# Two-layer trunk of spatial gating, retention and feed-forward blocks

A Trainium2 kernel in Tile, and a series of changes to it. Each change is traced through the code, then its result is given.

The kernel keeps the residual in `X` and runs a gated spatial block, a retention block and two feed-forward blocks, with every large product split into high and low float32r parts and summed in PSUM by `three`. `seven` forms a product of two-by-two blocks with seven block products; `project_t` and `project_n` do plain projections. `jobs` is a list in which each job names weight steps (fetch, sum, high, low) that run a fixed number of weighted jobs ahead of its matmuls, while `Chain` spreads operand preparation over later jobs. After a norm, `ready` writes `xs` and queues `turn_late`, which transposes one chunk of 128 tokens into `xn` and copies it to `XR` when `late_one` is called. Tile orders the engines and DMAs; most tiles share the 38 slots of tag `g` in `gen`, and PSUM has the four tiles `ps0` to `ps3` that `PS` and `done` hand round.

## The inputs

The reference program's inputs, by name, type and shape:

~~~text
x: float32 [1, 512, 1024]
positions: int32 [1, 512]
mix_norm_g: float32 [2, 1024]
ffn_norm_g: float32 [2, 1024]
final_norm_g: float32 [1024]
sgu_w_in: float32 [1, 1024, 2048]
sgu_w_s: float32 [1, 8, 128, 128]
sgu_b_s: float32 [1, 8, 128]
sgu_ln_g: float32 [1, 1024]
sgu_ln_b: float32 [1, 1024]
sgu_w_out: float32 [1, 1024, 1024]
ret_w_in: float32 [1, 1024, 6144]
ret_gn_g: float32 [1, 2048]
ret_w_out: float32 [1, 2048, 1024]
ffn_w_gu: float32 [2, 1024, 5632]
ffn_w_down: float32 [2, 2816, 1024]
~~~

## The kernel

This version passes the check below. Parts that the changes do not touch are left out, as marked.

~~~python
from contextlib import ExitStack
import concourse.bass as bass
import concourse.tile as tile
from concourse import mybir
from concourse.masks import make_identity
from concourse._compat import with_exitstack
F32 = mybir.dt.float32
F32R = mybir.dt.float32r
I32 = mybir.dt.int32
AF = mybir.ActivationFunctionType
ALU = mybir.AluOpType
PSUM = bass.MemoryType.PSUM
P = 128
T = 512
D = 1024
NC = T // P
KD = D // P
FF = 2816
KF = FF // P
HEADS = 4
GROUPS = 8
WAKE = 5
PREP = 5
FETCH = 8
ADD = 8
STEP = 3
LOAD = 3
HIGH = 6
SUM = 7
N_GEN = 38
N_TMP = 5
L6 = 0
L4 = 0
VO = (0,1)
EPS = 1e-6
INV2PI = 0.15915494309189535
TWOPI = 6.283185307179586
def inv2pi_parts():
    parts, rest, bit = [], INV2PI_EXACT, 14
    for _ in range(5):
        whole = rest >> (EXACT_BITS - bit)
        parts.append(float(whole) * 2.0 ** -bit)
        rest -= whole << (EXACT_BITS - bit)
        bit += 12
    return parts
EXACT_BITS = 96
INV2PI_EXACT = 0x28BE60DB9391054A7F09D5F4
class Job:
    def __init__(self, run, steps=(), work=True):
        self.run, self.steps, self.work = run, list(steps), work
class Chain:
    going = []
    def __init__(self, *steps):
        self.steps = list(steps)
        self.step()
        Chain.going.append(self)
    def step(self):
        if self.steps:
            self.steps.pop(0)()
    def finish(self):
        while self.steps:
            self.step()
    @staticmethod
    def all_step():
        going, Chain.going = Chain.going, []
        for c in going:
            c.step()
        Chain.going = [c for c in going + Chain.going if c.steps]
def pipeline(jobs):
    weighted = [j for j in jobs if j.steps]
    leads = sorted({n for j in weighted for n, _ in j.steps})
# ... lines 72 to 86 left out
def trunk(ctx, tc, x, positions, mix_g, ffn_g, fin_g, sgu_w_in, sgu_w_s, sgu_b_s, sgu_ln_g, sgu_ln_b,
          sgu_w_out, ret_w_in, ret_gn_g, ret_w_out, ffn_w_gu, ffn_w_down, invf, decay, out):
    nc = tc.nc
    const = ctx.enter_context(tc.tile_pool(name="const", bufs=1))
    xpool = ctx.enter_context(tc.tile_pool(name="xpool", bufs=1))
    gen = ctx.enter_context(tc.tile_pool(name="gen", bufs=N_GEN))
    xp = ctx.enter_context(tc.tile_pool(name="xp", bufs=2))
    tmp = ctx.enter_context(tc.tile_pool(name="tmp", bufs=N_TMP))
    small = ctx.enter_context(tc.tile_pool(name="small", bufs=2))
    psp = ctx.enter_context(tc.tile_pool(name="psp", bufs=1, space=PSUM))
    W2 = 2 * T
    H = T // 2
    def G(name, dtype=F32, shape=(P, 2, T)):
        return gen.tile(list(shape), dtype, tag="g", name=name)
    def XT(name, shape=(P, KD, T)):
        return xp.tile(list(shape), F32R, tag="x", name=name)
    def TMP(name):
        return tmp.tile([P, T], F32, tag="t", name=name)
    ps_free = [0, 1, 2, 3]
    ps_held = []
    def PS(name, shape=(P, 2, T)):
        s = ps_free.pop(0)
        t = psp.tile(list(shape), F32, tag=f"ps{s}", name=name)
        ps_held.append((t, s))
        return t
    def done(*tiles):
        for t in tiles:
            i = next(i for i, (u, _) in enumerate(ps_held) if u is t)
            ps_free.append(ps_held.pop(i)[1])
    def f32(t):
        return t.bitcast(F32)
    jobs = []
    def then(fn, work=False):
        jobs.append(Job(fn, work=work))
    late = []
    def late_one():
        if late:
            late.pop(0)()
    ident = const.tile([P, P], F32, name="ident")
    make_identity(nc, ident)
    ones = const.tile([P, P], F32, name="ones")
    nc.gpsimd.memset(ones, 1.0)
    eps = const.tile([P, 1], F32, name="eps")
    nc.gpsimd.memset(eps, EPS)
    onesr = const.tile([P, P], F32R, name="onesr")
    nc.vector.tensor_copy(onesr, ones)
    nc.scalar.activation(const.tile([P, 1], F32, name="first"), ones[:, 0:1], AF.Gelu_apprx_tanh)
# ... lines 134 to 138 left out
    def load_rows(queue, name, *srcs):
        n = sum(w.shape[0] * w.shape[1] for w in srcs) // P
        rows_in[name] = const.tile([n, P], F32, name=f"{name}_rows")
        r = 0
        for w in srcs:
            k = w.shape[0] * w.shape[1] // P
            queue.dma_start(rows_in[name][r:r + k], w.rearrange("l (m p) -> (l m) p", p=P))
            r += k
    def rows_to_cols(name):
        n = rows_in[name].shape[0]
        ps = PS(f"{name}_ps")
        nc.tensor.transpose(ps[:, 0, 0:n], rows_in[name], ident[0:n, 0:n])
        cols = const.tile([P, n], F32, name=f"{name}_cols")
        nc.vector.tensor_copy(cols, ps[:, 0, 0:n])
        done(ps)
        return lambda m: cols[:, m:m + 1]
    def fetch_tile(name, w, k0, nk, slices):
        wr = G(f"wr_{name}")
        c = 0
        for c0, n in slices:
            src = w[k0 * P:(k0 + nk) * P, c0:c0 + n].rearrange("(a p) n -> p a n", p=P)
            nc.sync.dma_start(wr[:, 0:nk, c:c + n], src)
            c += n
        return wr
    def halves(src, name, nk=2, cols=None):
        wh, wl = G(f"wh_{name}", F32R), G(f"wl_{name}", F32R)
        h, l, s = wh[:, 0:nk, :], wl[:, 0:nk, :], src[:, 0:nk, :]
        def high():
            if cols is None:
                nc.scalar.activation(h, s, AF.Copy)
            else:
                for a in range(nk):
                    nc.scalar.activation(h[:, a, :], s[:, a, :], AF.Copy, scale=cols[a])
        def low():
            if cols is None:
                nc.vector.tensor_tensor(l, s, f32(h), ALU.subtract)
            else:
                for a in range(nk):
                    nc.vector.scalar_tensor_tensor(l[:, a, :], s[:, a, :], cols[a], f32(h[:, a, :]), ALU.mult, ALU.subtract)
        return (wh, wl), high, low
    class Weights:
        def __init__(self, name, w, k0, slices, col_of=None):
            self.name, self.w, self.k0, self.slices = name, w, k0, slices
            self.cols = None if col_of is None else [col_of(k0 + a) for a in range(2)]
        def fetch(self):
            self.raw = fetch_tile(self.name, self.w, self.k0, 2, self.slices)
        def high(self):
            (self.h, self.l), high, self.low = halves(self.raw, self.name, 2, self.cols)
            high()
        def job(self, run):
            return Job(run, [(FETCH, self.fetch), (HIGH, self.high), (PREP, lambda: self.low())])
    def three(o, ah, al, bh, bl, start, stop):
        nc.tensor.matmul(o, ah, bh, start=start, stop=False, skip_group_check=True)
        nc.tensor.matmul(o, ah, bl, start=False, stop=False, skip_group_check=True)
        nc.tensor.matmul(o, al, bh, start=False, stop=stop, skip_group_check=True)
    xn = {}
    X = xpool.tile([P, NC, D], F32, name="X")
    def project_t(name, w, slices, evac, col_of=None, halves=False, mid=None):
        ws = [Weights(f"{name}_{kp}", w, 2 * kp, slices, col_of) for kp in range(KD // 2)]
        ps = []
        def run(kp, t0, t1):
            if not ps:
                ps.extend(PS(f"ps_{name}_{i}") for i in range(2))
            for m in range(4):
                o = ps[m // 2][:, m % 2, t0:t1]
                for a in range(2):
                    k = 2 * kp + a
                    sl = slice(m * P, (m + 1) * P)
                    first = k == 0 and (t1 == T)
                    three(o, ws[kp].h[:, a, sl], ws[kp].l[:, a, sl], xn["h"][:, k, t0:t1], xn["l"][:, k, t0:t1],
                          first, k == KD - 1)
        for kp in range(KD // 2):
            if halves:
                jobs.append(ws[kp].job(lambda kp=kp: run(kp, H, T)))
                if kp in (0, 2):
                    then(late_one)
            else:
                jobs.append(ws[kp].job(lambda kp=kp: run(kp, 0, T)))
            if mid and kp in mid:
                then(mid[kp])
        rest = []
        if halves:
            for kp in range(KD // 2):
                rest.append(Job(lambda kp=kp: run(kp, 0, H)))
                if mid and ("h", kp) in mid:
                    rest.append(Job(mid["h", kp], work=False))
        rest.append(Job(lambda: (evac(ps), done(*ps)), work=False))
        if not halves:
            jobs.extend(rest)
        return rest
    def project_n(name, w, slices, evac, col_of=None):
        ws = [Weights(f"{name}_{kp}", w, 2 * kp, slices, col_of) for kp in range(KD // 2)]
        ps = []
        def run(kp):
            if not ps:
                ps.extend(PS(f"ps_{name}_{i}") for i in range(2))
            for c in range(NC):
                natural_step(ps[c // 2][:, c % 2, :], c, kp, (ws[kp].h, ws[kp].l))
        for kp in range(KD // 2):
            jobs.append(ws[kp].job(lambda kp=kp: run(kp)))
        then(lambda: (evac(ps), done(*ps)))
    def natural_step(o, c, kp, w):
        wh, wl = w
        for a in range(2):
            k = 2 * kp + a
            sl = slice(c * P, (c + 1) * P)
            three(o, xn["h"][:, k, sl], xn["l"][:, k, sl], wh[:, a, :], wl[:, a, :], k == 0, k == KD - 1)
    ORDER = ("P1", "P7", "P6", "Q4", "P5", "P2", "P3")
    LATER = ("P1", "P7", "P6", "P2", "P5", "Q4", "P3")
    BLOCKS = {"P1": ("11",), "P7": ("22", "12"), "P6": ("22", "12", "11"), "Q4": ("22", "12", "11", "21"),
              "P5": ("12", "11"), "P2": ("21",), "P3": ("22",)}
    FROM = {"P6": "P7", "Q4": "P6"}
    def seven(name, w, groups, c1, c2, A, evac, mid=None, look=3, turned=False, order=ORDER, dma=(), onto=(),
              between=()):
        later = {"P6": L6, "Q4": L4} if "P6" in onto else {}
        steps = [(g, s, min(2, len(up) - s)) for g, (up, low) in enumerate(groups) for s in range(0, len(up), 2)]
        chain = {"P1": "X", "P7": "Y", "P6": "X", "Q4": "Y", "P5": "X", "P2": "Z", "P3": "X"}
        asks = [(p, g) for p in order for g in range(len(groups))]
        raw = {}
        parts = {}
        acc = {}
        def source(b, g, s, nk):
            k0 = groups[g][int(b[0]) - 1][s]
            c0 = (c1, c2)[int(b[1]) - 1]
            return w[k0 * P:(k0 + nk) * P, c0:c0 + T].rearrange("(a p) n -> p a n", p=P)
        def load(p, b, g, s, nk):
            raw[p, b, g, s] = G(f"wr_{name}_{p}{b}_{g}_{s}")
            nc.sync.dma_start(raw[p, b, g, s][:, 0:nk, :], source(b, g, s, nk))
        def add(p, b, g, s, nk):
            nc.gpsimd.dma_start(raw[p, 0, g, s][:, 0:nk, :], source(b, g, s, nk), accum_op=ALU.add)
        def fetch(p, g, s, nk):
            bs = BLOCKS[p]
            def first():
                load(p, bs[0], g, s, nk)
                raw[p, 0, g, s] = raw[p, bs[0], g, s]
            def second(b):
                return lambda: load(p, b, g, s, nk)
            if p in dma:
                n = len(bs) - 1
                return [(ADD + STEP * (n - 1) + LOAD, first)] + [
                    (ADD + STEP * (n - 1 - i), lambda b=b: add(p, b, g, s, nk)) for i, b in enumerate(bs[1:])]
            if p in FROM:
                return [(FETCH, second("21"))] if p == "Q4" and p not in onto else []
            if p == "P5":
                return [(FETCH, first)]
            return [(FETCH, first)] + [(FETCH, second(b)) for b in bs[1:]]
        def prepare(p, g, s, nk):
            lows = {}
            def plus(a, b):
                a, b = raw[a][:, 0:nk, :], raw[b][:, 0:nk, :]
                nc.vector.tensor_tensor(a, a, b, ALU.add)
            def total():
                if p in FROM:
                    raw[p, 0, g, s] = raw[FROM[p], 0, g, s]
                if p == "P7":
                    plus((p, 0, g, s), (p, "12", g, s))
                elif p == "P5":
                    plus((p, 0, g, s), ("P1", "11", g, s))
                elif p == "P6" and p not in onto:
                    plus((p, 0, g, s), ("P1", "11", g, s))
                elif p == "Q4" and p not in onto:
                    plus((p, 0, g, s), (p, "21", g, s))
            def high():
                parts[p, g, s], high_, lows[0] = halves(raw[p, 0, g, s], f"{name}_{p}_{g}_{s}", nk)
                high_()
            def low():
                lows[0]()
                for q in onto:
                    if FROM[q] == p:
                        add(p, BLOCKS[q][-1], g, s, nk)
            return ([] if p in dma else [(SUM, total)]) + [(HIGH, high), (PREP, low)]
# ... lines 310 to 312 left out
        def matmuls(p, g, s, nk, c):
# ... lines 314 to 316 left out
            cs = slice(c * P, (c + 1) * P)
            first = p in opens and (g, s) == steps[0][0:2]
            last = p in closes and (g, s, nk) == steps[-1]
            if not turned:
                for a in range(nk):
                    three(o[:, c, :], ah[:, s + a, cs], al[:, s + a, cs], wh[:, a, :], wl[:, a, :],
                          first and a == 0, last and a == nk - 1)
                return
            for m in (2 * c, 2 * c + 1):
                ms = slice(m * P, (m + 1) * P)
                for a in range(nk):
                    three(o[:, m, :], wh[:, a, ms], wl[:, a, ms], ah[:, s + a, :], al[:, s + a, :],
                          first and a == 0 and m == 2 * c, last and a == nk - 1)
        def run(i):
            p, (g, s, nk) = order[i // len(steps)], steps[i % len(steps)]
            if p in opens and i % len(steps) == 0:
                acc[chain[p]] = PS(f"{chain[p]}_{name}", (P, 4, H) if turned else (P, 2, T))
            if s == 0:
                j = asks.index((p, g))
                for q in asks[j:j + look]:
                    A(*q, ask=True)
            n = i % len(steps)
            if p != order[-1]:
                for c in range(2):
                    matmuls(p, g, s, nk, c)
                if n == len(steps) - 1:
                    evac(p, acc, None)
                    if p in closes:
                        done(acc[chain[p]])
            elif n < len(steps) - 2:
                for c in range(2):
                    matmuls(p, g, s, nk, c)
            elif n == len(steps) - 1:
                for c in range(2):
                    for st_ in steps[-2:]:
                        matmuls(p, *st_, c)
                    evac(p, acc, c)
                done(acc["X"])
            if mid and (p, n) in mid:
                mid[p, n]()
        for i in range(len(order) * len(steps)):
            p, st_ = order[i // len(steps)], steps[i % len(steps)]
            jobs.append(Job(lambda i=i: run(i), [(n - later.get(p, 0), step) for n, step in fetch(p, *st_) + prepare(p, *st_)]))
            if p == order[0] and i % len(steps) == len(steps) - 1:
                jobs.extend(between)
    def rows(k0, n):
        return [(list(range(k0, k0 + n // 2)), list(range(k0 + n // 2, k0 + n)))]
    def combos(name, quarter, sizes):
        made = {}
        sums = {}
        def new(n, g, dtype=F32):
            return G(f"{name}_{n}_{g}", dtype, (P, 4, H))[:, 0:sizes[g], :]
        def summed(n, g, a, b, op, dst=None):
            sums[n, g] = new(n, g) if dst is None else sums[dst, g]
            nc.vector.tensor_tensor(sums[n, g], a, b, op)
        def A(p, g, ask=False):
            if (p, g) not in made:
                sign = -1.0 if p in ("P5", "P3") else 1.0
                h, l = new(f"{p}h", g, F32R), new(f"{p}l", g, F32R)
                def src():
                    if p in ("P1", "Q4", "P2"):
                        return quarter(g, *{"P1": (0, 0), "Q4": (1, 1), "P2": (0, 1)}[p])
                    return sums[{"P7": "S3", "P6": "S2", "P5": "S1", "P3": "S2"}[p], g]
                def total():
                    if p == "P7":
                        summed("S3", g, quarter(g, 0, 0), quarter(g, 1, 0), ALU.subtract)
                    elif p == "P6":
                        summed("S1", g, quarter(g, 1, 0), quarter(g, 1, 1), ALU.subtract)
                        summed("S2", g, sums["S1", g], quarter(g, 0, 0), ALU.subtract)
                    elif p == "P3":
                        summed("S4", g, sums["S2", g], quarter(g, 0, 1), ALU.add, "S2")
                def high():
                    nc.scalar.activation(h, src(), AF.Copy, scale=sign)
                def low():
                    if sign == 1.0:
                        nc.vector.tensor_tensor(l, src(), f32(h), ALU.subtract)
                    else:
                        nc.vector.scalar_tensor_tensor(l, src(), sign, f32(h), ALU.mult, ALU.subtract)
                made[p, g] = Chain(*([total] if p in ("P7", "P6", "P3") else []), high, low), (h, l)
            chain, hl = made[p, g]
            if not ask:
                chain.finish()
            return hl
        return A
    def into_x(name, w, groups, A, ready=None, mid=None, look=3, halves=(0, 1)):
        norm = chunk_norm(name, ready) if ready else None
        def plus(i, j, ps, op, cs=(0, 1)):
            c0 = 2 * halves[i]
            q = X[:, c0 + cs[0]:c0 + cs[-1] + 1, j * T:(j + 1) * T]
            nc.vector.tensor_tensor(q, q, ps[:, cs[0]:cs[-1] + 1, :], op)
        def evac(p, acc, c):
            if p == "P1":
                t, q = G(f"s1_{name}"), X[:, 2 * halves[0]:2 * halves[0] + 2, 0:T]
# ... lines 410 to 442 left out
        else:
            seven(name, w, groups, 0, T, A, evac, mid, look, order=LATER, dma=("P7", "P5"), onto=("Q4",))
    def last_rows(name, w, raws, ready, mid=None):
        where = [(r, a) for r, (get, ks) in enumerate(raws) for a in range(len(ks))]
        tiles = [k for get, ks in raws for k in ks]
# ... lines 448 to 459 left out
        ws = {(kp, j): Weights(f"{name}_{kp}_{j}", w, tiles[2 * kp], ((j * T, T),), None)
              for kp in range(kt // 2) for j in range(2)}
        def step(kp, j, c):
            if c not in ps:
                ps[c] = PS(f"ps_{name}_{c}")
# ... lines 465 to 479 left out
        def chunk(c, kps, js):
            for j in js:
                for kp in kps:
                    step(kp, j, c)
# ... lines 484 to 492 left out
        def start(kp, j):
            left(where[2 * kp][0], 1)
            step(kp, j, 3)
            left(where[2 * kp][0], 0)
# ... lines 497 to 510 left out
    def rsqrt_cols(src, n, scale, name):
        def new(q, bufs=2):
            return small.tile([P, n], F32, tag=f"{q}{n}", name=f"{q}_{name}", bufs=bufs)
        a = new("ra")
        nc.vector.tensor_scalar(a, src, scale, EPS, ALU.mult, ALU.add)
        i = small.tile([P, n], I32, tag=f"ri{n}", name=f"ri_{name}", bufs=2)
# ... lines 517 to 526 left out
    def rows_of(cols, dst, name):
        ch = small.tile([P, NC], F32R, tag="ch", name=f"ch_{name}")
        nc.vector.tensor_copy(ch, cols)
        cl = small.tile([P, NC], F32R, tag="cl", name=f"cl_{name}")
        nc.vector.tensor_tensor(cl, cols, f32(ch), ALU.subtract)
        ps = PS(f"rp_{name}")
        for i, part in enumerate((ch, cl)):
            dg = tmp.tile([P, NC, P], F32R, tag="t", name=f"dg{i}_{name}")
# ... lines 535 to 539 left out
    def gain_tile(name, g):
        t = G(name, F32, (P, D))
        nc.sync.dma_start(t, g.to_broadcast([P, D]))
        return t
    def chunk_norm(name, ready):
        ss = small.tile([P, NC], F32, tag="ss", name=f"ss_{name}")
        part = small.tile([P, 2 * NC], F32, tag="ss0", name=f"ss0_{name}")
        def norm(c, j=None):
            if j is None:
                sq = G(f"sq_{name}_{c}", F32, (P, D))
                nc.scalar.activation(sq, X[:, c, :], AF.Square, accum_out=ss[:, c:c + 1])
# ... lines 551 to 559 left out
    def norm_factor(ss, n, name):
        k = ss.shape[1]
        a, root, r, t, u, z = (small.tile([P, k], F32, tag=f"nf{k}{i}", name=f"nf{i}_{name}", bufs=4) for i in range(6))
        nc.scalar.activation(root, ss, AF.Sqrt, scale=1.0 / n, bias=eps)
        nc.vector.tensor_scalar(a, ss, 1.0 / n, EPS, ALU.mult, ALU.add)
        nc.vector.reciprocal(r, root)
        nc.vector.tensor_tensor(t, r, a, ALU.mult)
        nc.vector.tensor_tensor(t, t, r, ALU.mult)
        nc.vector.tensor_scalar(u, t, -0.5, 1.5, ALU.mult, ALU.add)
        nc.vector.tensor_tensor(z, u, r, ALU.mult)
        return z
    def turn(c, src, name):
        ps = PS(f"xT_{name}_{c}", (P, KD, P))
        for k in range(KD):
            nc.tensor.transpose(ps[:, k, :], src[:, k * P:(k + 1) * P], ident)
        if xn.get("name") != name:
            xn.update(name=name, h=XT(f"XH_{name}"), l=XT(f"XL_{name}"))
        cs = slice(c * P, (c + 1) * P)
        nc.scalar.activation(xn["h"][:, :, cs], ps, AF.Copy)
        nc.vector.tensor_tensor(xn["l"][:, :, cs], ps, f32(xn["h"][:, :, cs]), ALU.subtract)
        return ps
    def normed(name, g, more=None):
        gt = []
        def ready(c, r):
            if not gt:
                gt.append(gain_tile(f"g_{name}", g))
            xs = G(f"xs_{name}_{c}", F32, (P, D))
            nc.vector.scalar_tensor_tensor(xs, X[:, c, :], r, gt[0], ALU.mult, ALU.mult)
            def turn_late():
                ps = turn(c, xs, name)
                if more is not None:
                    more(c, ps)
                done(ps)
            late.append(turn_late)
        return ready
    XR = {}
    def raw_copy(name):
        def copy(c, ps):
            if (name, c // 2) not in XR:
                XR[name, c // 2] = [G(f"xr_{name}_{c // 2}_{j}", F32, (P, 4, H)) for j in range(2)]
            cs = slice((c % 2) * P, (c % 2 + 1) * P)
            for j in range(2):
                nc.scalar.activation(XR[name, c // 2][j][:, :, cs], ps[:, 4 * j:4 * j + 4, :], AF.Copy)
        return copy
    def xA(name):
        made = {}
        def qr(i, j):
            return XR[name, 1 - i][j]
        s1 = []
        def A(p, g=0, ask=False):
            if p in ("P1", "P2", "Q4"):
                i, j = {"P1": (1, 0), "P2": (1, 1), "Q4": (0, 1)}[p]
                return tuple(xn[q][:, 4 * j:4 * j + 4, i * H:(i + 1) * H] for q in "hl")
            if p not in made:
                sign = -1.0 if p in ("P5", "P3") else 1.0
                h, l = (G(f"x{p}{q}_{name}", F32R, (P, 4, H)) for q in "hl")
                if p == "P6":
                    A("P5")
                elif p == "P3":
                    A("P6")
                s = G(f"x{p}_{name}", F32, (P, 4, H)) if p in ("P7", "P5") else s1[0]
                if p == "P5":
                    s1.append(s)
                def total():
                    a, b, op = {"P7": (qr(0, 0), qr(1, 0), ALU.subtract), "P5": (qr(1, 0), qr(1, 1), ALU.subtract),
                                "P6": (s, qr(0, 0), ALU.subtract), "P3": (s, qr(0, 1), ALU.add)}[p]
                    nc.vector.tensor_tensor(s, a, b, op)
                def high():
                    nc.scalar.activation(h, s, AF.Copy, scale=sign)
                def low():
                    nc.vector.scalar_tensor_tensor(l, s, sign, f32(h), ALU.mult, ALU.subtract)
                made[p] = Chain(total, high, low), (h, l)
            chain, hl = made[p]
            if not ask:
                chain.finish()
            return hl
        return A
    fin = []
    def finish(c, r):
        if not fin:
            fin.append(gain_tile("g_fin", fin_g[None, :]))
        for j in range(2):
            js = slice(j * T, (j + 1) * T)
            o = TMP(f"o{c}_{j}")
            nc.vector.scalar_tensor_tensor(o, X[:, c, js], r, fin[0][:, js], ALU.mult, ALU.mult)
            nc.sync.dma_start(out[c * P:(c + 1) * P, js], o)
    ss2 = small.tile([P, NC], F32, tag="ss2", name="ss2", bufs=1)
    w_in = sgu_w_in[0]
    def load_x(c):
        for j in range(2):
            nc.sync.dma_start(X[:, c, j * T:(j + 1) * T], x[c * P:(c + 1) * P, j * T:(j + 1) * T])
    def square_in(c):
        sq = G(f"xq{c}", F32, (P, D))
        if c == 0:
            nc.vector.scalar_tensor_tensor(sq, X[:, c, :], 1.0, X[:, c, :], ALU.mult, ALU.mult, accum_out=ss2[:, c:c + 1])
        else:
            nc.scalar.activation(sq, X[:, c, :], AF.Square, accum_out=ss2[:, c:c + 1])
# ... lines 657 to 682 left out
    st = [small.tile([P, 2, nc.vector.BN_STATS_DIM], F32, tag=f"bn{c}", name=f"bn{c}", bufs=1) for c in range(NC)]
    def activate_v(j, ps):
        for i in range(2):
            v[i][j] = G(f"v{i}_{j}")
            for a in range(2):
                c = 2 * i + a
                nc.scalar.activation(v[i][j][:, a, :], ps[i][:, a, :], AF.Gelu_apprx_tanh, scale=rc[:, c:c + 1])
                nc.vector.bn_stats(st[c][:, j, :], v[i][j][:, a, :])
# ... lines 691 to 693 left out
    CS = const.tile([P, 2, T], F32, name="CS")
    def rotary_tables():
        pos = tmp.tile([P, T], I32, tag="t", name="pos")
        nc.sync.dma_start(pos, positions.to_broadcast([P, T]))
        inv = const.tile([P, 1], F32, name="inv")
# ... lines 699 to 710 left out
        def frac(t, o):
            n_terms[0] += 1
            n = tmp.tile([P, T], I32, tag="t", name=f"turn{n_terms[0]}")
            nc.vector.tensor_copy(n, t)
            nc.vector.tensor_tensor(o, t, n, ALU.subtract)
            return o
# ... lines 717 to 744 left out
    def gn_col(m):
        return gain_col(m)
    def lng_col(g):
        return gain_col(16 + g)
    def lnb_col(g):
        return gain_col(24 + g)
# ... lines 751 to 755 left out
    R = G("R0")[:, 0, :]
# ... lines 757 to 765 left out
    def prepare_bias():
        ps = PS("rowsum", (P, GROUPS, P))
        for j in range(2):
            nc.tensor.matmul(ps[:, 4 * j:4 * j + 4, :], ones, wst[:, 4 * j:4 * j + 4, :], start=True, stop=True)
        for g in range(GROUPS):
            nc.vector.scalar_tensor_tensor(add_b[:, g, :], ps[:, g, :], lnb_col(g), add_b[:, g, :], ALU.mult, ALU.add)
        done(ps)
    def normalize_v():
        mv = small.tile([P, NC, 2], F32, tag="mv", name="mv", bufs=1)
# ... lines 775 to 781 left out
    def after_v1(ps):
        rows_of(rc, R, "n0")
        activate_v(1, ps)
        normalize_v()
        prepare_mix()
    rotary = rotary_tables()
    def turn_tables():
        next(rotary, None)
# ... lines 790 to 823 left out
    def feed_forward(l, ready):
# ... lines 825 to 829 left out
        def hidden(u, i):
            gates[u].finish()
            return hq[u][i]
        xparts = xA(f"f{l}")
        def first_evac(ps):
            sl = G(f"silu{l}_l")
            nc.scalar.activation(sl, ps[0], AF.Silu)
            e = G(f"hf{l}")
            nc.vector.tensor_tensor(e, sl, ps[1], ALU.mult)
            first.append(e)
        def gather():
            he.extend([[G(f"he{l}_{a}_{i}", F32, (P, 4, H)) for i in range(2)] for a in range(2)])
            for a in range(2):
                for i in range(2):
                    nc.scalar.activation(he[a][i][:, 2, :], first[0][:, a, i * H:(i + 1) * H], AF.Copy)
        def unit(u, mid=None, between=()):
            st_ = {}
            def copy(key, src):
                st_[key] = G(f"{key}_{l}_{u}", F32, (P, 4, H))
                nc.scalar.activation(st_[key], src, AF.Copy)
            def product(i, r, g, parts):
                for ms, part in parts:
                    dst = he[part][i][:, 0:2, :] if u == 4 else hq[u][i][:, ms, :]
                    nc.vector.scalar_tensor_tensor(dst, r[:, ms, :], -1.0, g[:, ms, :], ALU.mult, ALU.mult)
            def evac(p, acc, c):
                if p == "P7":
                    copy("y7", acc["Y"])
                    hq[u][0] = st_["y7"]
                elif p == "P1":
                    copy("s1", acc["X"])
                    hq[u][1] = st_["s1"]
                elif p == "P6":
                    copy("u2", acc["X"])
                elif p in ("Q4", "P2"):
                    a, ps = (st_["u2"], acc["Y"]) if p == "Q4" else (st_["s1"], acc["Z"])
                    gates[u] = Chain(lambda: nc.vector.tensor_tensor(a, a, ps, ALU.add),
                          lambda: nc.scalar.activation(a, a, AF.Silu),
                          *([lambda: product(0, st_["y7"], a, [(slice(0, 2), 0), (slice(2, 4), 1)] if u == 4 else [(slice(0, 4), 0)])] if p == "Q4" else []))
                elif p == "P5":
                    nc.vector.tensor_tensor(st_["y7"], st_["y7"], acc["X"], ALU.add)
                    if u == 4:
                        gather()
                elif p == "P3":
                    product(1, acc["X"], st_["s1"], [(slice(2 * c, 2 * c + 2), c)])
            seven(f"gu{l}_{u}", w, rows(0, KD), u * T, FF + u * T, xparts, evac, mid, turned=True, order=LATER, dma=("P7",), onto=("Q4",),
                  between=between)
        t = [list(range(4 * u, 4 * u + 4)) for u in range(5)]
        A = [combos(f"h{l}_0", lambda g, i, j: hidden(j, 1 - i), (4,)),
             combos(f"h{l}_1", lambda g, i, j: he[j][i][:, 0:3, :] if g else hidden(2 + j, i), (4, 3))]
        rest = project_t(f"gl{l}", w, ((20 * P, 2 * P), (FF + 20 * P, 2 * P)), first_evac, halves=True,
                  mid={("h", 0): lambda: xparts("P5", ask=True), ("h", 1): lambda: xparts("P7", ask=True), ("h", 2): lambda: xparts("P6", ask=True),
                       ("h", 3): lambda: xparts("P3", ask=True)})
        unit(0, between=rest)
        unit(1, {("P2", 1): lambda: A[0]("P1", 0, ask=True), ("P5", 0): lambda: A[0]("P7", 0, ask=True), ("P3", 1): lambda: A[0]("P6", 0, ask=True)})
        into_x(f"dn{l}_0", ffn_w_down[l], [(t[0], t[1])], A[0], halves=(1, 0))
        unit(2, {**{(p, 0): turn_tables for p in LATER}, ("P3", 1): turn_tables} if l == 0 else None)
        unit(3)
        unit(4, {("P2", 1): lambda: A[1]("P1", 0, ask=True), ("P5", 0): lambda: A[1]("P7", 0, ask=True), ("P3", 1): lambda: A[1]("P6", 0, ask=True)})
        into_x(f"dn{l}_1", ffn_w_down[l], [(t[2], t[3]), ([16, 17, 20], [18, 19, 21])], A[1], ready, look=5)
    feed_forward(0, normed("r", mix_g[1:2], raw_copy("r")))
    xparts = xA("r")
    rw = ret_w_in[0]
    zq = [[None, None] for _ in range(HEADS)]
    def rotate(ps, name):
        cb = CS[:, 0:1, :].to_broadcast([P, 2, T])
        sb = CS[:, 1:2, :].to_broadcast([P, 2, T])
        tc_, ts_ = G(f"tc_{name}"), G(f"ts_{name}")
        nc.vector.tensor_tensor(tc_, ps, cb, ALU.mult)
        nc.vector.tensor_tensor(ts_, ps, sb, ALU.mult)
        def rest():
            nc.vector.tensor_tensor(tc_[:, 0, :], tc_[:, 0, :], ts_[:, 1, :], ALU.subtract)
            nc.vector.tensor_tensor(tc_[:, 1, :], tc_[:, 1, :], ts_[:, 0, :], ALU.add)
        h, l = G(f"{name}h", F32R), G(f"{name}l", F32R)
        return (h, l), (rest, lambda: nc.scalar.activation(h, tc_, AF.Copy),
                        lambda: nc.vector.tensor_tensor(l, tc_, f32(h), ALU.subtract))
    OFF = (0, 512, 0, 896)
    def head(hd):
        st_ = {}
        ready = []
        def after_qk(ps):
            dec = TMP(f"dec{hd}")
            nc.sync.dma_start(dec, decay[hd])
            q, k = rotate(ps[0], f"q{hd}"), rotate(ps[1], f"k{hd}")
            st_["qk"] = [dec, q, k]
        def rotated(i):
            hl, steps = st_["qk"][1 + i]
            st_["qk"][1 + i] = hl, Chain(*steps)
        def ready_to_score():
            st_["s"] = [(G(f"{n}{hd}", F32R, (P, W2)), const.tile([P, H], F32R, tag=n, name=f"{n}2_{hd}")) for n in ("sh", "sl")]
        def scores(i):
            dec = st_["qk"][0]
            for _, chain in st_["qk"][1:]:
                chain.finish()
            (qh, ql), (kh, kl) = (hl for hl, _ in st_["qk"][1:])
            sh, sl = st_["s"]
            t0, n = i * P, T - i * P
            if i % 2 == 0:
                st_["sc"] = PS(f"sc{hd}_{i}")
            o = st_["sc"][:, i % 2, 0:n]
            ss_ = slice(i * P, (i + 1) * P)
            for d in range(2):
                three(o, kh[:, d, ss_], kl[:, d, ss_], qh[:, d, t0:T], ql[:, d, t0:T], d == 0, d == 1)
            s = TMP(f"s{hd}_{i}")
            h, l = (t[1] if i == 2 else t[0][:, OFF[i]:OFF[i] + n] for t in (sh, sl))
            ready.append(Chain(lambda: nc.vector.tensor_tensor(s[:, 0:n], o, dec[:, 0:n], ALU.mult),
                               lambda: nc.scalar.activation(h, s[:, 0:n], AF.Copy),
                               lambda: nc.vector.tensor_tensor(l, s[:, 0:n], f32(h), ALU.subtract)))
            if i % 2 == 1:
                done(st_["sc"])
        def evac(p, acc, c):
            if p == "P1":
                st_["s1"] = G(f"s1_{hd}")
# ... lines 942 to 945 left out
            elif p == "P6":
                st_["u2"] = G(f"u2_{hd}")
                nc.scalar.activation(st_["u2"], acc["X"], AF.Copy)
            elif p in ("Q4", "P2"):
                i = 0 if p == "Q4" else 1
                r, ps = st_["s1" if i else "u2"], acc["Z" if i else "Y"]
                h, l = G(f"vh{hd}_{i}", F32R), G(f"vl{hd}_{i}", F32R)
                ready.append(Chain(lambda: nc.vector.tensor_tensor(r, r, ps, ALU.add),
                                   lambda: nc.scalar.activation(h, r, AF.Copy),
                                   lambda: nc.vector.tensor_tensor(l, r, f32(h), ALU.subtract)))
                st_["v", i] = h, l
            elif p == "P5":
                y, g = st_["y7"], G(f"sg{hd}_0")
                st_["g", 0] = g
                ready.append(Chain(lambda: nc.vector.tensor_tensor(y, y, acc["X"], ALU.add),
                                   lambda: nc.scalar.activation(g, y, AF.Silu, scale=-1.0)))
            else:
                if c == 0:
                    st_["g", 1] = G(f"sg{hd}_1")
                nc.scalar.activation(st_["g", 1][:, c, :], acc["X"][:, c, :], AF.Silu, scale=-1.0)
        def values():
            for chain in ready:
                chain.finish()
            sh, sl = st_["s"]
            ss = small.tile([P, NC], F32, tag="oss", name=f"oss{hd}")
            o = [None, None]
            for i in VO:
                o = PS(f"pv{hd}_{i}")
                for a in (1, 0):
                    t = 2 * i + a
                    for b in range(t + 1):
                        vh, vl = st_["v", b // 2]
                        c0 = OFF[b] + (t - b) * P
                        h, l = (s_[b == 2][:, c0:c0 + P] for s_ in (sh, sl))
                        three(o[:, a, :], h, l, vh[:, b % 2, :], vl[:, b % 2, :], b == 0, b == t)
                    sq = TMP(f"osq{hd}_{t}")
                    nc.scalar.activation(sq, o[:, a, :], AF.Square, accum_out=ss[:, t:t + 1])
                ro = norm_factor(ss[:, 2 * i:2 * i + 2], T, f"o{hd}_{i}")
                for a in (1, 0):
                    g = st_["g", i][:, a, :]
                    nc.vector.scalar_tensor_tensor(g, o[:, a, :], ro[:, a:a + 1], g, ALU.mult, ALU.mult)
                done(o)
        def turn_z():
            for i in VO:
                zq[hd][i] = G(f"z{hd}_{i}", F32, (P, 4, H))
                ps = PS(f"zT{hd}_{i}", (P, 4, H))
                for m in range(4):
                    for a in range(2):
                        nc.tensor.transpose(ps[:, m, a * P:(a + 1) * P], st_["g", i][:, a, m * P:(m + 1) * P], ident)
                for m in range(4):
                    nc.scalar.activation(zq[hd][i][:, m, :], ps[:, m, :], AF.Copy, scale=gn_col(4 * hd + m))
                done(ps)
        def first(mid):
            return project_t(f"qk{hd}", rw, ((hd * 256, 256), (D + hd * 256, 256)), after_qk, halves=(hd == 0), mid=mid)
        def second(mid=None, between=()):
            seven(f"vg{hd}", rw, rows(0, KD), 2 * D + hd * T, 4 * D + hd * T, xparts, evac,
                  {("P7", 0) if hd == 0 else ("P1", 1): lambda: rotated(0), ("P7", 1): lambda: rotated(1),
                   ("P2", 1): lambda: (ready_to_score(), scores(0), scores(1)),
                   ("P5", 1): lambda: (scores(2), scores(3)), **(mid or {})}, order=LATER, dma=("P7", "P5"), onto=("Q4",),
                  between=between)
            if hd < 3:
                then(values)
        return first, second, turn_z, values
    outA = combos("z", lambda g, i, j: zq[2 * g + j][i], (4, 4))
    heads = [head(hd) for hd in range(HEADS)]
    for hd, (first, second, turn_z, values) in enumerate(heads):
        rest = ()
        if hd == 0:
            rest = first({("h", 0): lambda: xparts("P5", ask=True), ("h", 1): lambda: xparts("P7", ask=True), ("h", 2): lambda: xparts("P6", ask=True),
                   ("h", 3): lambda: xparts("P3", ask=True)})
        else:
            first({2: heads[hd - 1][2]})
        second({("P6", 1): lambda: outA("P1", 0, ask=True), ("Q4", 0): lambda: outA("P7", 0, ask=True), ("Q4", 1): lambda: outA("P6", 0, ask=True)} if hd == 3 else None, rest)
    t = [list(range(4 * hd, 4 * hd + 4)) for hd in range(HEADS)]
    into_x("ro", ret_w_out[0], [(t[0], t[1]), (t[2], t[3])], outA, normed("f1", ffn_g[1:2], raw_copy("f1")),
           {("P1", 1): heads[3][3], ("P7", 1): heads[3][2]})
    feed_forward(1, finish)
    pipeline(jobs)
_INS = ["x", "positions", "mix_norm_g", "ffn_norm_g", "final_norm_g", "sgu_w_in", "sgu_w_s", "sgu_b_s", "sgu_ln_g",
        "sgu_ln_b", "sgu_w_out", "ret_w_in", "ret_gn_g", "ret_w_out", "ffn_w_gu", "ffn_w_down"]
def _constants():
    import numpy as np
    half = 128
    invf = (1.0 / (10000.0 ** (np.arange(half) / half))).astype(np.float32).reshape(half, 1)
    log_gamma = np.log1p(-(2.0 ** (-5.0 - np.arange(HEADS)))).astype(np.float32).astype(np.float64)
    diff = (np.arange(T)[None, :] - np.arange(P)[:, None]).astype(np.float64)
    table = np.where(diff >= 0, np.exp(log_gamma[:, None, None] * np.maximum(diff, 0.0)), 0.0) / 16.0
    return {"invf": invf, "decay": table.astype(np.float32)}
def kernel(**inputs):
# ... lines 1035 to 1042 left out
    args = [nc.dram_tensor(n, a.shape, mybir.dt.from_np(a.dtype), kind="ExternalInput").ap() for n, a in arrays.items()]
    args.append(nc.dram_tensor("out_0", (T, D), F32, kind="ExternalOutput").ap())
# ... lines 1045 to 1049 left out
~~~

## The check

Each version is built for the chip and then run in the instruction-level simulator with its race detector on. The run must end, and the outputs must be finite and agree with the reference within bounds. A version can fail by a data race (a PSUM bank conflict among them), a semaphore race, a deadlock, NaN or inf, wrong values, a read of memory that it has not written, or a refusal by the build. The simulator fills memory that was never written with NaN and refuses most reads of bytes that still belong to an earlier tile. Tile gives a tile its slot at its first write; tiles of one tag take their slots in the order in which the code first writes them, while other ready work may be reordered; a deadlock over slots is found when the kernel is built.

## Change 1, to the kernel above

~~~diff
--- before.py
+++ after.py
@@ -31,7 +31,7 @@
 N_TMP = 5
 L6 = 0
 L4 = 0
-VO = (0,1)
+KP0 = 0
 EPS = 1e-6
 INV2PI = 0.15915494309189535
 TWOPI = 6.283185307179586
@@ -333,7 +333,7 @@
                 acc[chain[p]] = PS(f"{chain[p]}_{name}", (P, 4, H) if turned else (P, 2, T))
             if s == 0:
                 j = asks.index((p, g))
-                for q in asks[j:j + look]:
+                for q in asks[j:j + (1 if between and i == 0 else look)]:
                     A(*q, ask=True)
             n = i % len(steps)
             if p != order[-1]:
@@ -357,8 +357,11 @@
         for i in range(len(order) * len(steps)):
             p, st_ = order[i // len(steps)], steps[i % len(steps)]
             jobs.append(Job(lambda i=i: run(i), [(n - later.get(p, 0), step) for n, step in fetch(p, *st_) + prepare(p, *st_)]))
-            if p == order[0] and i % len(steps) == len(steps) - 1:
-                jobs.extend(between)
+            if between and p == order[0]:
+                if i == 0:
+                    then(late_one)
+                if i == len(steps) - 1:
+                    jobs.extend(between)
     def rows(k0, n):
         return [(list(range(k0, k0 + n // 2)), list(range(k0 + n // 2, k0 + n)))]
     def combos(name, quarter, sizes):
@@ -586,9 +589,10 @@
             xs = G(f"xs_{name}_{c}", F32, (P, D))
             nc.vector.scalar_tensor_tensor(xs, X[:, c, :], r, gt[0], ALU.mult, ALU.mult)
             def turn_late():
-                ps = turn(c, xs, name)
-                if more is not None:
-                    more(c, ps)
+                with tc.high_priority():
+                    ps = turn(c, xs, name)
+                    if more is not None:
+                        more(c, ps)
                 done(ps)
             late.append(turn_late)
         return ready
@@ -969,7 +973,7 @@
             sh, sl = st_["s"]
             ss = small.tile([P, NC], F32, tag="oss", name=f"oss{hd}")
             o = [None, None]
-            for i in VO:
+            for i in (1, 0):
                 o = PS(f"pv{hd}_{i}")
                 for a in (1, 0):
                     t = 2 * i + a
@@ -986,7 +990,7 @@
                     nc.vector.scalar_tensor_tensor(g, o[:, a, :], ro[:, a:a + 1], g, ALU.mult, ALU.mult)
                 done(o)
         def turn_z():
-            for i in VO:
+            for i in (1, 0):
                 zq[hd][i] = G(f"z{hd}_{i}", F32, (P, 4, H))
                 ps = PS(f"zT{hd}_{i}", (P, 4, H))
                 for m in range(4):
~~~

The change adds a `late_one` call after the first job of a `seven` given `between`, shortens that job's look-ahead to one, runs `turn_late` under `tc.high_priority()`, and fixes `values` and `turn_z` to order (1, 0). Two things are to be checked: whether the prioritised `turn_late` gets its PSUM and `gen` slots without a circular wait, and whether every `zq` and `st_["g", i]` half is written before its reader.

`turn` takes one of the four entries of `ps_free`. When `late_one` runs after `kp` 0 and 2, `project_t` holds two, so the turn has a third, and `done(ps)` returns it. Its only first writes in `gen` are the two `XR` tiles of a half. Priority picks among ready work, while tiles of tag `g` keep the order of the code, so the slots are handed out in code order. Chunks 2 and 3 serve `run(kp, H, T)`; the two calls take chunks 0 and 1, and the call added in `seven` finds `late` empty. The shorter ask only moves operand tiles to the later `("h", n)` entries.

`values` finishes every chain in `ready` first, and each pass over `i` fills and reads its own `ss[:, 2 * i:2 * i + 2]` and `st_["g", i]`. `turn_z` follows, as entry 2 of the next head's `first`, or at `("P7", 1)` in `ro`. `zq[3]` is first read by the `P6` total of group 1, asked at `P7` step 2. Both halves exist by then in either order.

Verdict: it passes the check.

Result: the version passed the check.

## Change 2, on top of change 1

~~~diff
--- before.py
+++ after.py
@@ -29,9 +29,6 @@
 SUM = 7
 N_GEN = 38
 N_TMP = 5
-L6 = 0
-L4 = 0
-KP0 = 0
 EPS = 1e-6
 INV2PI = 0.15915494309189535
 TWOPI = 6.283185307179586
@@ -250,7 +247,7 @@
     FROM = {"P6": "P7", "Q4": "P6"}
     def seven(name, w, groups, c1, c2, A, evac, mid=None, look=3, turned=False, order=ORDER, dma=(), onto=(),
               between=()):
-        later = {"P6": L6, "Q4": L4} if "P6" in onto else {}
+        behind = {"Q4": 1} if "P6" in onto else {}
         steps = [(g, s, min(2, len(up) - s)) for g, (up, low) in enumerate(groups) for s in range(0, len(up), 2)]
         chain = {"P1": "X", "P7": "Y", "P6": "X", "Q4": "Y", "P5": "X", "P2": "Z", "P3": "X"}
         asks = [(p, g) for p in order for g in range(len(groups))]
@@ -356,7 +353,7 @@
                 mid[p, n]()
         for i in range(len(order) * len(steps)):
             p, st_ = order[i // len(steps)], steps[i % len(steps)]
-            jobs.append(Job(lambda i=i: run(i), [(n - later.get(p, 0), step) for n, step in fetch(p, *st_) + prepare(p, *st_)]))
+            jobs.append(Job(lambda i=i: run(i), [(n - behind.get(p, 0), step) for n, step in fetch(p, *st_) + prepare(p, *st_)]))
             if between and p == order[0]:
                 if i == 0:
                     then(late_one)
@@ -571,7 +568,7 @@
         nc.vector.tensor_scalar(u, t, -0.5, 1.5, ALU.mult, ALU.add)
         nc.vector.tensor_tensor(z, u, r, ALU.mult)
         return z
-    def turn(c, src, name):
+    def turn(c, src, name, more=None):
         ps = PS(f"xT_{name}_{c}", (P, KD, P))
         for k in range(KD):
             nc.tensor.transpose(ps[:, k, :], src[:, k * P:(k + 1) * P], ident)
@@ -580,6 +577,8 @@
         cs = slice(c * P, (c + 1) * P)
         nc.scalar.activation(xn["h"][:, :, cs], ps, AF.Copy)
         nc.vector.tensor_tensor(xn["l"][:, :, cs], ps, f32(xn["h"][:, :, cs]), ALU.subtract)
+        if more is not None:
+            more(c, ps)
         return ps
     def normed(name, g, more=None):
         gt = []
@@ -590,9 +589,7 @@
             nc.vector.scalar_tensor_tensor(xs, X[:, c, :], r, gt[0], ALU.mult, ALU.mult)
             def turn_late():
                 with tc.high_priority():
-                    ps = turn(c, xs, name)
-                    if more is not None:
-                        more(c, ps)
+                    ps = turn(c, xs, name, more)
                 done(ps)
             late.append(turn_late)
         return ready
@@ -875,13 +872,13 @@
                         gather()
                 elif p == "P3":
                     product(1, acc["X"], st_["s1"], [(slice(2 * c, 2 * c + 2), c)])
-            seven(f"gu{l}_{u}", w, rows(0, KD), u * T, FF + u * T, xparts, evac, mid, turned=True, order=LATER, dma=("P7",), onto=("Q4",),
+            seven(f"gu{l}_{u}", w, rows(0, KD), u * T, FF + u * T, xparts, evac, mid, turned=True, order=LATER, dma=("P7", "P5") if between else ("P7",), onto=("P6", "Q4") if between else ("Q4",),
                   between=between)
         t = [list(range(4 * u, 4 * u + 4)) for u in range(5)]
         A = [combos(f"h{l}_0", lambda g, i, j: hidden(j, 1 - i), (4,)),
              combos(f"h{l}_1", lambda g, i, j: he[j][i][:, 0:3, :] if g else hidden(2 + j, i), (4, 3))]
-        rest = project_t(f"gl{l}", w, ((20 * P, 2 * P), (FF + 20 * P, 2 * P)), first_evac, halves=True,
-                  mid={("h", 0): lambda: xparts("P5", ask=True), ("h", 1): lambda: xparts("P7", ask=True), ("h", 2): lambda: xparts("P6", ask=True),
+        rest = project_t(f"gl{l}", w, ((20 * P, 2 * P), (FF + 20 * P, 2 * P)), first_evac, halves=(1,),
+                  mid={("h", 0): lambda: xparts("P7", ask=True), ("h", 1): lambda: xparts("P5", ask=True), ("h", 2): lambda: xparts("P6", ask=True),
                        ("h", 3): lambda: xparts("P3", ask=True)})
         unit(0, between=rest)
         unit(1, {("P2", 1): lambda: A[0]("P1", 0, ask=True), ("P5", 0): lambda: A[0]("P7", 0, ask=True), ("P3", 1): lambda: A[0]("P6", 0, ask=True)})
@@ -1000,12 +997,12 @@
                     nc.scalar.activation(zq[hd][i][:, m, :], ps[:, m, :], AF.Copy, scale=gn_col(4 * hd + m))
                 done(ps)
         def first(mid):
-            return project_t(f"qk{hd}", rw, ((hd * 256, 256), (D + hd * 256, 256)), after_qk, halves=(hd == 0), mid=mid)
+            return project_t(f"qk{hd}", rw, ((hd * 256, 256), (D + hd * 256, 256)), after_qk, halves=(0, 2) if hd == 0 else (), mid=mid)
         def second(mid=None, between=()):
             seven(f"vg{hd}", rw, rows(0, KD), 2 * D + hd * T, 4 * D + hd * T, xparts, evac,
                   {("P7", 0) if hd == 0 else ("P1", 1): lambda: rotated(0), ("P7", 1): lambda: rotated(1),
                    ("P2", 1): lambda: (ready_to_score(), scores(0), scores(1)),
-                   ("P5", 1): lambda: (scores(2), scores(3)), **(mid or {})}, order=LATER, dma=("P7", "P5"), onto=("Q4",),
+                   ("P5", 1): lambda: (scores(2), scores(3)), **(mid or {})}, order=LATER, dma=("P7", "P5"), onto=("P6", "Q4") if between else ("Q4",),
                   between=between)
             if hd < 3:
                 then(values)
@@ -1015,7 +1012,7 @@
     for hd, (first, second, turn_z, values) in enumerate(heads):
         rest = ()
         if hd == 0:
-            rest = first({("h", 0): lambda: xparts("P5", ask=True), ("h", 1): lambda: xparts("P7", ask=True), ("h", 2): lambda: xparts("P6", ask=True),
+            rest = first({("h", 0): lambda: xparts("P7", ask=True), ("h", 1): lambda: xparts("P5", ask=True), ("h", 2): lambda: xparts("P6", ask=True),
                    ("h", 3): lambda: xparts("P3", ask=True)})
         else:
             first({2: heads[hd - 1][2]})
~~~

The change accumulates `P6` and `P5` weights by DMA in `seven` calls given `between`, shortens `Q4` leads by one wherever `P6` is in `onto`, asks `P7` before `P5`, and passes `halves` as tuples. Two things are to be checked: whether each `add` into the shared `raw` tile falls after the earlier product's `low` and before the next one's `high`, and whether first writes in `gen` fit its 38 slots without a circular wait.

Let J be the first job of such a `seven`. With two steps per product, `P7` is at J+2 and J+3, `P6` at J+4 and J+5, `Q4` at J+10 and J+11. The `low` of `P7`, lead 5, runs at J-3 and J-2 and then adds block 11; the `high` of `P6`, lead 6, runs at J-2 and J-1, one job after the add for its step. The `low` of `P6` adds block 21 at J-1 and J; the `high` of `Q4`, now lead 5, comes at J+5 and J+6. Tile waits for each accumulate to complete, which the Trainium skill's "DMA: Bandwidth & Descriptors" requires before other accesses to those bytes.

At J the leads leave 8 project parts, 4 tiles for `P1`, 6 for `P7`, 4 for `P6`, 3 for `P2`, 2 for `P5` and 4 of `XR`: 31 of 38. The ten operand tiles asked during `between` arrive as the project, `P1` and `XR` tiles leave. `P6` still finishes `P5` before overwriting `s1[0]`, and the tuples are tested only for truth.

Verdict: it passes the check.

Result: the version passed the check.

## Change 3, on top of change 1

~~~diff
--- before.py
+++ after.py
@@ -210,7 +210,7 @@
         for kp in range(KD // 2):
             if halves:
                 jobs.append(ws[kp].job(lambda kp=kp: run(kp, H, T)))
-                if kp in (0, 2):
+                if kp == KP0:
                     then(late_one)
             else:
                 jobs.append(ws[kp].job(lambda kp=kp: run(kp, 0, T)))
~~~

The change makes `project_t` with `halves` queue `late_one` only after `kp == KP0`, with `KP0` at 0, instead of after 0 and 2. Two things are to be checked: whether both halves of the first-half columns of `xn` and `XR` are written before their first reader, and whether the `xs` tile held until the call in `seven` leaves `gen` enough slots for the weights fetched meanwhile.

When `project_t` starts, the turns of chunks 0 and 1 are queued; `run(0, H, T)` already uses chunks 2 and 3. The first runs after `kp` 0 and creates `XR[name, 0]`; the second runs at `then(late_one)`, behind the job with `i == 0`. Between them, `run(kp, H, T)` reads columns H to T, and that job asks only `P1`, whose pair (1, 0) is the same columns. Columns 0 to H are read by `run(kp, 0, H)`, and `XR[name, 0]` by the `("h", n)` asks. All of these stand in `between`, after job 1, so both chunks are written first.

The waiting `xs` has only the transposes as readers. At the first job the leads leave 8 project parts, 6 tiles for `P1`, 6 for `P7`, 4 for `P6`, 3 for `P2`, 1 for `P5`, 4 of `XR` and this `xs`: 33 of 38. The second turn finds `XR[name, 0]` and `xn` made, so it needs no `gen` slot. In PSUM it takes the fourth entry beside the project's two and `X`. No circle forms.

Verdict: it passes the check.

Result: the version passed the check.

## Change 4, on top of change 3

~~~diff
--- before.py
+++ after.py
@@ -31,7 +31,7 @@
 N_TMP = 5
 L6 = 0
 L4 = 0
-KP0 = 0
+KP0 = 1
 EPS = 1e-6
 INV2PI = 0.15915494309189535
 TWOPI = 6.283185307179586
@@ -333,7 +333,7 @@
                 acc[chain[p]] = PS(f"{chain[p]}_{name}", (P, 4, H) if turned else (P, 2, T))
             if s == 0:
                 j = asks.index((p, g))
-                for q in asks[j:j + (1 if between and i == 0 else look)]:
+                for q in asks[j:j + look]:
                     A(*q, ask=True)
             n = i % len(steps)
             if p != order[-1]:
~~~

The change sets `KP0` to 1 and restores the full `look` for the asks in the first job of a `seven` given `between`. Two things are to be checked: whether the `xs` tiles awaiting `late_one` leave `gen` slots for the weights written before them, and whether both chunks of `XR[name, 0]` are written before any `total` that the first job's asks start.

Two `xs` tiles wait when `project_t` starts, for chunks 0 and 1; `run(0, H, T)` already uses chunks 2 and 3. Only the transposes in `turn` read an `xs`, and they take a slot of `psp`. At `kp` 1 the leads leave 8 project parts, 6 tiles for `P1`, 5 for `P7`, 2 of `XR` and these 2: 23 of 38, so the weights are not held up.

After `kp` 1 one turn runs and creates `XR["f0", 0]`; `raw_copy` fills 128 of the 256 columns in each of its two tiles. The other turn is queued by `then(late_one)` behind the job with `i == 0`. That job now asks `asks[0:3]`: `P1`, `P7`, `P6`. `A("P7", ask=True)` builds `Chain(total, high, low)`, whose constructor calls `self.step()`, so `total` runs at once. It subtracts `qr(1, 0)`, which is `XR["f0", 0][0]`, over all 256 columns. Half of them have not been written and still hold the bytes of the slot's earlier tile, so the `P7` operand is built from foreign data.

Verdict: it reads memory that it has not written, or goes out of bounds.

Result: the version read memory that it had not written, or went out of bounds.

~~~text
RuntimeError: Attempt to read data for sbuf tensor xr_f0_0_0_1411 (id: 239) accessed memory that's potentially conflicting with
  - xs_f0_3_1179 (line 100, id: 205)
~~~

## Change 5, on top of change 3

~~~diff
--- before.py
+++ after.py
@@ -31,7 +31,7 @@
 N_TMP = 5
 L6 = 0
 L4 = 0
-KP0 = 0
+KP0 = 2
 EPS = 1e-6
 INV2PI = 0.15915494309189535
 TWOPI = 6.283185307179586
@@ -608,11 +608,11 @@
     def xA(name):
         made = {}
         def qr(i, j):
-            return XR[name, 1 - i][j]
+            return XR[name, i][j]
         s1 = []
         def A(p, g=0, ask=False):
             if p in ("P1", "P2", "Q4"):
-                i, j = {"P1": (1, 0), "P2": (1, 1), "Q4": (0, 1)}[p]
+                i, j = {"P1": (0, 0), "P2": (0, 1), "Q4": (1, 1)}[p]
                 return tuple(xn[q][:, 4 * j:4 * j + 4, i * H:(i + 1) * H] for q in "hl")
             if p not in made:
                 sign = -1.0 if p in ("P5", "P3") else 1.0
~~~

The change sets `KP0` to 2 and exchanges the two token halves in `xA`, so `P1` and `P2` take columns 0 to `H` and `Q4` the rest. Two things are to be checked: whether `turn` has written those columns of `xn["h"]` and `xn["l"]` before `P1` reads them, and whether every consumer of the products, including `hidden`, `evac` and `into_x` with its `halves`, agrees on which half each holds.

`turn` fills 128 columns of `xn["h"]` and `xn["l"]` per chunk. When `project_t` starts, chunks 0 and 1, columns 0 to H, are still queued. One is turned after `kp` 2; the other at `then(late_one)`, which is appended behind the job with `i == 0`. That job is the first step of `P1`, and with the new pair (0, 0) its operand is `xn[q][:, 0:4, 0:H]`. In the turned branch `three` streams `ah[:, s + a, :]`, all 256 columns, and its first matmul takes the high part. So 128 columns of `XH_f0` are read before any write, while they still hold an earlier tile of tag `x`.

The second place is broken too. `evac` puts the `P1` and `P2` result in `hq[u][1]`, `hidden(j, 1 - i)` makes it row half 0, and `halves=(1, 0)` adds that half to `X` chunks 2 and 3, though it now comes from tokens 0 to H. That needs two whole feed-forward units first; the unwritten read comes at the first `P1` matmul.

Verdict: it reads memory that it has not written, or goes out of bounds.

Result: the version read memory that it had not written, or went out of bounds.

~~~text
RuntimeError: Attempt to read data for sbuf tensor XH_f0_1244 (id: 214) accessed memory that's potentially conflicting with
  - XL_in_118 (line 102, id: 17)
~~~

## Change 6, on top of change 3

~~~diff
--- before.py
+++ after.py
@@ -31,7 +31,7 @@
 N_TMP = 5
 L6 = 0
 L4 = 0
-KP0 = 0
+KP0 = 2
 EPS = 1e-6
 INV2PI = 0.15915494309189535
 TWOPI = 6.283185307179586
@@ -333,7 +333,7 @@
                 acc[chain[p]] = PS(f"{chain[p]}_{name}", (P, 4, H) if turned else (P, 2, T))
             if s == 0:
                 j = asks.index((p, g))
-                for q in asks[j:j + (1 if between and i == 0 else look)]:
+                for q in asks[j:j + look]:
                     A(*q, ask=True)
             n = i % len(steps)
             if p != order[-1]:
~~~

The change sets `KP0` to 2, so `project_t` queues its one `late_one` after the third weight step, and gives the first job of `seven` the full `look` again. Two things are to be checked: whether the `P7` and `P5` sums begun by those asks read only written parts of `XR`, and whether `xs` tiles kept until their turn leave `gen` free of a circular wait.

One turn runs after `kp` 2 and makes `XR["f0", 0]`, filling 128 of 256 columns in both tiles. The last turn stands in `jobs` behind the first job of `seven`. That job has `i == 0`, so it asks three entries of `asks`: `P1`, `P7`, `P6`. `P1` is a view of columns H to T of `xn`, which are written. `A("P7", ask=True)` makes a `Chain`, and the constructor's `self.step()` runs `total` immediately: `qr(0, 0)` minus `qr(1, 0)`, the latter being `XR["f0", 0][0]` in full. Its other 128-column part has no write before this subtraction, and the slot's previous tile still owns those bytes. The `P5` sum that `P6` forces reads both tiles of the same half, but comes one ask later.

In `gen` nothing closes a circle. At `kp` 2 the leads leave 8 project parts, 6 tiles for `P1`, 6 for `P7`, 1 each for `P6` and `P2`, 2 of `XR` and 2 `xs`: 26 of 38. An `xs` is released by its transposes, which need only PSUM. The subtraction therefore executes on unwritten columns.

Verdict: it reads memory that it has not written, or goes out of bounds.

Result: the version read memory that it had not written, or went out of bounds.

~~~text
RuntimeError: Attempt to read data for sbuf tensor xr_f0_0_0_1442 (id: 242) accessed memory that's potentially conflicting with
  - wh_so_2_0_894 (line 100, id: 148)
~~~

## Change 7, on top of change 3

~~~diff
--- before.py
+++ after.py
@@ -333,7 +333,7 @@
                 acc[chain[p]] = PS(f"{chain[p]}_{name}", (P, 4, H) if turned else (P, 2, T))
             if s == 0:
                 j = asks.index((p, g))
-                for q in asks[j:j + (1 if between and i == 0 else look)]:
+                for q in asks[j:j + look]:
                     A(*q, ask=True)
             n = i % len(steps)
             if p != order[-1]:
~~~

The change restores the full `look` for the first job of a `seven` given `between`, which had asked for one operand only. Two things are to be checked: whether all of `XR[name, 0]` is written before the `total` steps that these asks run at once, and whether the operand tiles first written earlier in tag `g` leave slots for the weights and the remaining `turn_late`.

`project_t` starts with the turns of chunks 0 and 1 queued. One runs after `kp` 0; it creates `XR["f0", 0]`, and `raw_copy` writes `[:, :, cs]`, 128 of 256 columns, in both tiles. The next `late_one` is the `then(late_one)` behind the job with `i == 0`. That job takes `asks[0:3]`, now `P1`, `P7` and `P6`. For `P7`, `xA` builds `Chain(total, high, low)` and `self.step()` in the constructor runs `total` on the spot, with `qr(0, 0)` and `qr(1, 0)`. The latter is `XR["f0", 0][0]`, read across all 256 columns. The code writes the other 128 only afterwards, so Tile keeps that write behind this read, and the read finds bytes left by the slot's earlier tile.

The slots are not what decides. With 33 tiles live at that job, the sum of `P7` and the three tiles of `P5` make 37 of 38, and the remaining turn finds its `XR` tiles already made. The subtraction on half-written columns is reached, and the `P7` operand is wrong.

Verdict: it reads memory that it has not written, or goes out of bounds.

Result: the version read memory that it had not written, or went out of bounds.

~~~text
RuntimeError: Attempt to read data for sbuf tensor xr_f0_0_0_1382 (id: 237) accessed memory that's potentially conflicting with
  - so_h1_1_1105 (line 100, id: 182)
~~~

## Change 8, on top of change 1

~~~diff
--- before.py
+++ after.py
@@ -31,7 +31,6 @@
 N_TMP = 5
 L6 = 0
 L4 = 0
-KP0 = 0
 EPS = 1e-6
 INV2PI = 0.15915494309189535
 TWOPI = 6.283185307179586
@@ -333,7 +332,7 @@
                 acc[chain[p]] = PS(f"{chain[p]}_{name}", (P, 4, H) if turned else (P, 2, T))
             if s == 0:
                 j = asks.index((p, g))
-                for q in asks[j:j + (1 if between and i == 0 else look)]:
+                for q in asks[j:j + look]:
                     A(*q, ask=True)
             n = i % len(steps)
             if p != order[-1]:
@@ -357,11 +356,8 @@
         for i in range(len(order) * len(steps)):
             p, st_ = order[i // len(steps)], steps[i % len(steps)]
             jobs.append(Job(lambda i=i: run(i), [(n - later.get(p, 0), step) for n, step in fetch(p, *st_) + prepare(p, *st_)]))
-            if between and p == order[0]:
-                if i == 0:
-                    then(late_one)
-                if i == len(steps) - 1:
-                    jobs.extend(between)
+            if p == order[0] and i % len(steps) == len(steps) - 1:
+                jobs.extend(between)
     def rows(k0, n):
         return [(list(range(k0, k0 + n // 2)), list(range(k0 + n // 2, k0 + n)))]
     def combos(name, quarter, sizes):
~~~

The change removes `KP0` and the `late_one` call in `seven`, and restores the full `look` in the first job, keeping `tc.high_priority()` and the (1, 0) order. Two things are to be checked: whether the calls after `kp` 0 and 2 empty `late` before the asks read `XR`, and whether the prioritised `turn_late` and the earlier asks obtain their slots without a circular wait.

`run(kp, H, T)` uses chunks 2 and 3, so chunks 0 and 1 are what `late` holds when `project_t` starts. `if kp in (0, 2)` queues a call after `kp` 0 and another after `kp` 2, and both precede `kp` 3 and the first job of `seven`. There the full `look` asks `P1`, `P7` and `P6`. The `P7` total reads `XR[name, 0][0]`, and the `P5` chain that `P6` finishes reads both tiles of that half. The two turns have written all 256 columns of each.

`KP0` has no reader left in the code. Priority chooses among ready instructions; first writes of tag `g` keep code order. At the first job the leads leave 8 project parts, 6 tiles for `P1`, 6 for `P7`, 4 for `P6`, 3 for `P2`, 1 for `P5` and 4 of `XR`: 32. The asks add the `P7` sum and three tiles of `P5`: 36 of 38, and the `P7` and `P5` totals then release two `XR` tiles. In PSUM a turn is the third of four beside the project's pair. Nothing waits on a later first write.

Verdict: it passes the check.

Result: the version passed the check.

## Change 9, on top of change 2

~~~diff
--- before.py
+++ after.py
@@ -190,7 +190,7 @@
         nc.tensor.matmul(o, al, bh, start=False, stop=stop, skip_group_check=True)
     xn = {}
     X = xpool.tile([P, NC, D], F32, name="X")
-    def project_t(name, w, slices, evac, col_of=None, halves=False, mid=None):
+    def project_t(name, w, slices, evac, col_of=None, halves=(), mid=None):
         ws = [Weights(f"{name}_{kp}", w, 2 * kp, slices, col_of) for kp in range(KD // 2)]
         ps = []
         def run(kp, t0, t1):
@@ -207,7 +207,7 @@
         for kp in range(KD // 2):
             if halves:
                 jobs.append(ws[kp].job(lambda kp=kp: run(kp, H, T)))
-                if kp in (0, 2):
+                if kp in halves:
                     then(late_one)
             else:
                 jobs.append(ws[kp].job(lambda kp=kp: run(kp, 0, T)))
~~~

The change makes `halves` a tuple in `project_t` and queues `late_one` after each `kp` it names: 1 in `feed_forward`, 0 and 2 in head 0. Two things are to be checked: whether every `turn_late` has run before its `xn` columns and `XR` tiles are read, and whether the `xs` tile that now waits for the call in `seven` leaves `gen` without a circular wait.

In head 0 the tuple is (0, 2), so both remaining turns, chunks 0 and 1, run inside `project_t`, and the call in `seven` finds `late` empty. In `feed_forward` it is (1,): one turn follows `run(1, H, T)`, the other follows the job with `i == 0`. Until then only columns H to T are read, by `run(kp, H, T)` and by the one ask of that job, `P1`. `run(kp, 0, H)` and the asks at `("h", 0)`, `P7`, and `("h", 1)`, `P5`, come in `between`, after job 1. Heads 1 to 3 pass (), which takes the undivided branch.

At `kp` 1 the leads leave 8 project parts, 4 tiles for `P1`, 5 for `P7`, 1 for `P5`, 2 of `XR` and 2 `xs`: 22 of 38. At the first job of `seven` it is 8, 4, 6, 4 for `P6`, 3 for `P2`, 2 for `P5`, 4 of `XR` and one `xs`: 32. That `xs` leaves after its transposes, whose turn makes no `gen` tile and takes the fourth PSUM entry beside the project's two and `X`. The first writes proceed.

Verdict: it passes the check.

Result: the version passed the check.
